# A change to a kernel

A Trainium2 kernel in raw Bass. Each change is traced through the code before it is run; then its result is given, and at the end why.

## The inputs

From the reference program:

~~~python
D_MODEL = 2048
BATCH = 1
SEQ = 256
DEPTH = 1
D_MIX = D_MODEL
D_CONF = D_MIX // 2
D_SC = D_MIX - D_CONF
CONF_KERNEL = 31
SC_KERNEL = 3
D_IN_PROJ = 2 * D_CONF + 3 * D_SC
PEER_HEADS = 8
N_KEYS = 128
N_EXPERTS = N_KEYS * N_KEYS
D_KEY = 256
D_HALF = D_KEY // 2
TOPK_HALF = 16
TOPK = 16
TOKEN_BLOCK = 128
LN_EPS = 1e-5
DEEPNORM_ALPHA = (2.0 * DEPTH) ** 0.25
DEEPNORM_BETA = (8.0 * DEPTH) ** -0.25
kernel_name = 'hybrid_conformer_shortconv_peer_layer'
_drawn_inputs = setup_inputs
def setup_inputs(seed: int = 0) -> dict:
    key = jax.random.key(seed)
    ks = jax.random.split(key, 20)
    f32 = jnp.float32
    L = DEPTH
    def nrm(k, shape, scale):
        return jax.random.normal(k, shape, f32) * scale
    return {
        'x': jax.random.normal(ks[0], (BATCH, SEQ, D_MODEL), f32),
        'w_in': nrm(ks[1], (L, D_MODEL, D_IN_PROJ), D_MODEL ** -0.5),
        'b_in': nrm(ks[2], (L, D_IN_PROJ), 0.02),
        'conf_conv_w': nrm(ks[3], (L, CONF_KERNEL, D_CONF), CONF_KERNEL ** -0.5),
        'conf_conv_b': nrm(ks[4], (L, D_CONF), 0.02),
        'conf_ln_g': 1.0 + nrm(ks[5], (L, D_CONF), 0.02),
        'conf_ln_b': nrm(ks[6], (L, D_CONF), 0.02),
        'sc_conv_w': nrm(ks[7], (L, SC_KERNEL, D_SC), SC_KERNEL ** -0.5),
        'sc_conv_b': nrm(ks[8], (L, D_SC), 0.02),
        'w_out': nrm(ks[9], (L, D_MIX, D_MODEL), D_MIX ** -0.5 * DEEPNORM_BETA),
        'b_out': nrm(ks[10], (L, D_MODEL), 0.02),
        'ln1_g': 1.0 + nrm(ks[11], (L, D_MODEL), 0.02),
        'ln1_b': nrm(ks[12], (L, D_MODEL), 0.02),
        'w_q': nrm(ks[13], (L, D_MODEL, PEER_HEADS * D_KEY), D_MODEL ** -0.5),
        'sub_keys': nrm(ks[14], (L, PEER_HEADS, 2, N_KEYS, D_HALF), D_HALF ** -0.5),
        'peer_u': nrm(ks[15], (L, N_EXPERTS, D_MODEL), D_MODEL ** -0.5),
        'peer_v': nrm(ks[16], (L, N_EXPERTS, D_MODEL), DEEPNORM_BETA),
        'ln2_g': 1.0 + nrm(ks[17], (L, D_MODEL), 0.02),
        'ln2_b': nrm(ks[18], (L, D_MODEL), 0.02),
    }
def setup_inputs(seed=0):
    import zlib
    import numpy as np
    out = dict(_drawn_inputs(seed))
    spreads = {}
    factors = {'conf_ln_g': 2.901, 'conf_ln_b': 3.508, 'sc_conv_b': 2.734, 'ln2_g': 2.826, 'ln2_b': 2.842}
    for name, (base, spread) in spreads.items():
        noise = np.random.default_rng([zlib.crc32(name.encode()), seed]).standard_normal(out[name].shape)
        drawn = base * np.exp(spread * noise) if base else spread * noise
        out[name] = __import__('jax').numpy.asarray(drawn.astype(out[name].dtype))
    for name, factor in factors.items():
        out[name] = (out[name] * factor).astype(out[name].dtype)
    return out
~~~

## The kernel

This version passes the check below. Parts that the changes do not touch are left out, as marked.

~~~python
import concourse.bass as bass
from concourse import mybir
from contextlib import ExitStack
P = 128
T = 256
TB = T // P
D = 2048
KT = D // P
HALF = KT // 2
CONF_TILES = 8
SC_TILES = 8
TAPS = 31
SC_TAPS = 3
HEADS = 8
TOPK = 16
N_KEYS = 128
DCH = 512
NCH = D // DCH
GROUP = 4
GROUPS = N_KEYS // GROUP
# ... lines 21 to 27 stand in the diff
FRACTION = 0x007FFFFF
ONE = 0x3F800000
ALPHA = 2.0 ** 0.25
EPS = 1e-5
RAW = 4
# ... lines 33 to 37 left out
U_OUT = U_SC + 3 * 2 * SC_TILES
U_Q = U_OUT + NCH * HALF
U_UP = U_Q + 2 * 2 * HEADS
U_DOWN = U_UP + 2 * N_KEYS
U_END = U_DOWN + 2 * NCH * GROUPS
# ... lines 43 to 45 left out
U_ROUTED = U_UP + 40
GATE0 = 20
GATE_STEP = 3
COEF0_AT = 122
LAST = 4
G_LAST = GROUPS - LAST
U_LAST = U_DOWN + 2 * NCH * G_LAST
def gate_tile(m):
    return GATE0 + GATE_STEP * m
def gated_tokens(c):
    return BATCH * len([m for m in range(NB) if gate_tile(m) <= c])
def coef_slot(g):
    return g % 2 if g <= G_LAST else 2 + g - G_LAST - 1
def down_unit(g, j):
    if g < G_LAST:
        return U_DOWN + 2 * NCH * g + 2 * j
# ... lines 62 to 69 stand in the diff
PC_LG = PC_CB + CONF_TILES
PC_LB = PC_LG + CONF_TILES
PC_SW = PC_LB + CONF_TILES
PC_SB = PC_SW + SC_TILES * SC_TAPS
PC_END = PC_SB + SC_TILES
def build(nc, x_t, x_nat, w_in, w_out, w_q, u_w, v_w, params, sub_keys, b_out, ln1_g, ln1_b, ln2_g, ln2_b, out):
# ... lines 76 to 79 left out
    u32 = mybir.dt.uint32
# ... lines 81 to 85 left out
    with ctx:
        def sb(name, shape, dt, where=ctx):
            return where.enter_context(nc.sbuf_tensor(name, shape, dt))
        def sem(name):
            return ctx.enter_context(nc.semaphore(name))
# ... lines 91 to 93 left out
        stats = sb("stats", [P, TB, NCH, 6], f32)
# ... lines 95 to 97 left out
        iota_t = sb("iota_t", [P, N_KEYS, INNER], f16)
        tab1 = sb("tab1", [P, T], f16)
        tab2 = sb("tab2", [P, T], f16)
# ... lines 101 to 115 stand in the diff
        early = ExitStack()
        mix_hi = sb("mix_hi", [P, KT, T], f32r, early)
        mix_lo = sb("mix_lo", [P, KT, T], f32r, early)
# ... lines 119 to 133 left out
        iota = sb("iota", [P, P], f32, early)
        ident = sb("ident", [P, P], f32, early)
# ... lines 136 to 154 left out
        sel = sb("sel", [P, 3, TB, HEADS, TOPK], f32, route)
        ssum = sb("ssum", [P, TB, HEADS], f32, route)
        gate = sb("gate", [P, T], f32, route)
        gate_e = sb("gate_e", [P, T], u32, route)
        gate_m = sb("gate_m", [P, T], u32, route)
        gate_r = sb("gate_r", [P, T], f32, route)
        route.close()
        x1_place = ExitStack()
        sb("x1_pad", [P, 112, T], f32, x1_place)
# ... lines 164 to 173 stand in the diff
        def parts_of(u):
# ... lines 175 to 182 stand in the diff
            .rearrange("p (t w e) -> p w e t", t=BATCH, w=PARTS, e=N_KEYS)
        def gate_part(w, e0, e1):
            return gate_psum[:, w, e0:e1, :]
        def tile_pair(c):
            return hid[:, c, :]
# ... lines 188 to 190 left out
        def v_bank(j, b):
            return bank[(2 + 2 * j + b) % 8]
        USED0, GLU0, S0, TAPS0 = 1, 2, 2, 1
        raw_in = [sem(f"raw_in{i}") for i in range(RAW)]
        hi_done = sem("hi_done")
        lo_done = [sem(f"lo_done{i}") for i in range(SPLIT)]
        used = sem("used")
# ... lines 198 to 227 left out
        ln_var = sem("ln_var")
# ... lines 229 to 234 left out
        x1_out = sem("x1_out")
# ... lines 236 to 243 left out
        sel_done = sem("sel_done")
        sel_tr = sem("sel_tr")
        tabs_copied = sem("tabs_copied")
        tabs_done = sem("tabs_done")
        gelu_done = sem("gelu_done")
# ... lines 249 to 253 left out
        g_done = sem("g_done")
# ... lines 255 to 257 left out
        chi_done = sem("chi_done")
        clo_done = sem("clo_done")
        ln2_in = sem("ln2_in")
        ln2_rstd = sem("ln2_rstd")
        neg_done = sem("neg_done")
        normed = sem("normed")
        pool_ln = sem("pool_ln")
# ... lines 265 to 274 stand in the diff
            engine.wait_ge(lo_done[slot], u - slot + SPLIT)
        def vector_takes(u):
            if u < U_CONV:
                return True
            if U_Q <= u < U_ROUTED:
                return False
            return u >= U_ROUTED or u % 2 == 0
        @block.sync
        def _(sp):
            def load(slot, src, u=None):
                if u is not None:
                    wait_lo(sp, u - RAW, slot)
                sp.dma_start(raw[:, slot, :], src).then_inc(raw_in[slot], 16)
            def load_x(c):
                sp.dma_start(xt_raw[:, 4 * c:4 * c + 4, :], x_t[:, 4 * c:4 * c + 4, :]).then_inc(xt_in[c], 16)
# ... lines 290 to 297 left out
            def stream(src, base, first, end):
                with sp.Fori(first // RAW, end // RAW) as i:
                    for s in range(RAW):
                        load(s, src[RAW * i + s], base + RAW * i + s)
            stream(w_in, 0, RAW, 4 * RAW)
            sp.dma_start(acc[:, :, :], x_nat.rearrange("(b p) d -> p b d", p=P)).then_inc(xn_in, 16)
            stream(w_in, 0, 4 * RAW, 7 * RAW)
            sp.dma_start(bo[:, :], b_out.to_broadcast([P, D])).then_inc(bo_in, 16)
            stream(w_in, 0, 7 * RAW, 10 * RAW)
            sp.dma_start(keys[:, :], sub_keys).then_inc(keys_in, 16)
            stream(w_in, 0, 10 * RAW, U_OUT)
            stream(w_out, U_OUT, 0, U_Q - U_OUT)
            for dst, src in ((ln_g, ln1_g), (ln_b, ln1_b)):
                sp.dma_start(dst, src.to_broadcast([P, D])).then_inc(ln1_in, 16)
            stream(w_q, U_Q, 0, 2 * RAW)
            sp.wait_ge(x1_done, TB * NCH)
            sp.dma_start(x1_dram.rearrange("b p d -> p b d"), acc[:, :, :]).then_inc(x1_out, 16)
# ... lines 315 to 328 stand in the diff
                        u = down_unit(g, j) + h
                        load(u % RAW, v_w[2 * NCH * g + 2 * j + h], u)
            for n, (b, d) in enumerate(LN2_VECTOR):
                sp.wait_ge(fin, n + 1)
                sp.dma_start(out[b * P:(b + 1) * P, d * DCH:(d + 1) * DCH],
                             res[:, b, d * DCH:(d + 1) * DCH]).then_inc(out_done, 16)
            sp.wait_ge(out_done, 16 * NCH * TB)
        @block.gpsimd
        def _(pool):
            nc.gpsimd.iota(iota[:, :], [[1, P]], base=0, channel_multiplier=0,
                           allow_small_or_imprecise_dtypes=True).then_inc(iota_done, 1)
# ... lines 340 to 342 left out
            nc.gpsimd.memset(ident[:, :], 0.0).then_inc(pool_done, 1)
# ... lines 344 to 347 left out
            nc.gpsimd.affine_select(out=ident[:, :], in_=ident[:, :], compare_op=ALU.not_equal, fill=1.0,
                                    base=0, pattern=[[-1, P]], channel_multiplier=1).then_inc(pool_done, 1)
            def stream_rest(first, end):
                assert first % RAW == 0 and end % RAW == 0
                with pool.Fori(first // RAW, end // RAW) as i:
                    for s in range(RAW):
                        if not vector_takes(end - RAW + s):
                            pool.wait_ge(hi_done, RAW * i + s + 1)
                            nc.gpsimd.tensor_tensor(w_lo[s][:, :], raw[:, s, :], w_hi[s][:, :].bitcast(f32),
                                                    ALU.subtract).then_inc(lo_done[s], SPLIT)
            first_loop = -(-U_CONV // RAW) * RAW
            for u in range(U_CONV, first_loop):
                if not vector_takes(u):
                    pool.wait_ge(hi_done, u + 1)
                    nc.gpsimd.tensor_tensor(w_lo[u % SPLIT][:, :], raw[:, u % RAW, :],
# ... lines 363 to 369 stand in the diff
                pool.wait_ge(normed, 2 * n + 2)
                nc.gpsimd.tensor_tensor(res[:, b, sl], res[:, b, sl], ln2g[:, sl], ALU.mult).then_inc(pool_ln, 1)
                pool.wait_ge(pool_ln, n + 1)
                nc.gpsimd.tensor_tensor(res[:, b, sl], res[:, b, sl], ln2b[:, sl], ALU.add).then_inc(fin_pool, 1)
        @block.scalar
        def _(act):
# ... lines 376 to 382 stand in the diff
            def x_hi(c):
                act.wait_ge(xt_in[c], 16)
                nc.scalar.activation(xt_hi[:, 4 * c:4 * c + 4, :], xt_raw[:, 4 * c:4 * c + 4, :],
                                     ACT.Copy).then_inc(xhi_done, 1)
            hi(0, 0)
# ... lines 388 to 396 left out
            with act.Fori(0, CONF_TILES // 2) as i:
                for b in range(2):
# ... lines 399 to 402 left out
                    act.wait_ge(used, USED0 + u + 4)
# ... lines 404 to 449 left out
            act.wait_ge(ln_var, 2)
# ... lines 451 to 456 left out
            def scores_out(t):
                act.wait_ge(s_ready, t + 1)
                nc.scalar.activation(s_all[:, t, :], bank[6 + t % 2][:, 0:T], ACT.Copy).then_inc(s_copied, 1)
            for t in range(2 * HEADS):
# ... lines 461 to 464 left out
                act.wait_ge(used, USED0 + u + 2)
                if t >= 2:
                    act.wait_ge(s_ready, t - 1)
                nc.scalar.activation(q_t[t % 2][:, :], bank[4 + t % 2][:, 0:T], ACT.Copy).then_inc(qt_done, 1)
                hi(u + HLEAD + 1, u + HLEAD + 1)
# ... lines 470 to 488 stand in the diff
                    act.wait_ge(g_folded, m)
                nc.scalar.activation(gtmp[:, 0:e, :], gate_part(0, 0, e), ACT.Copy).then_inc(g_copied, 1)
            def coef_hi(g):
                act.wait_ge(g_folded, NB)
                if GROUP * (g + 1) > GATE0:
                    act.wait_ge(hid_done, GROUP * (g + 1) - GATE0)
                if g == 1:
                    act.wait_ge(used, USED0 + U_DOWN)
# ... lines 497 to 505 stand in the diff
                if c == 0:
                    scores_out(2 * HEADS - 1)
                if c == EXP_AT:
                    act.wait_ge(rt_exp_in, 1)
                    nc.scalar.activation(sel[:, 2], sel[:, 2], ACT.Exp).then_inc(rt_exp, 1)
                if c == SEL_AT:
# ... lines 512 to 541 stand in the diff
                    n_normed += 1
            for n, (b, d) in enumerate(LN2_POOL):
                act.wait_ge(fin_pool, n + 1)
                act.dma_start(out[b * P:(b + 1) * P, d * DCH:(d + 1) * DCH],
                              res[:, b, d * DCH:(d + 1) * DCH]).then_inc(out_done, 16)
        @block.vector
        def _(dve):
            tt = nc.vector.tensor_tensor
            ts = nc.vector.tensor_scalar
            stt = nc.vector.scalar_tensor_tensor
            def lo(u, slot_u):
                if vector_takes(slot_u):
                    dve.wait_ge(hi_done, u + 1)
                    hi_w, lo_w = parts_of(slot_u)
                    tt(lo_w[:, :], raw[:, slot_u % RAW, :], hi_w[:, :].bitcast(f32),
                       ALU.subtract).then_inc(lo_done[slot_u % SPLIT], SPLIT)
# ... lines 558 to 561 left out
            for n, (credit, count) in enumerate(credits):
                nc.vector.memset(stats[:, 0, 0, n:n + 1], 0.0).then_inc(credit, count)
# ... lines 564 to 588 left out
            chain = [0]
# ... lines 590 to 595 left out
            def x2_in(b, d):
# ... lines 597 to 601 left out
            def chunk_stats(b, d, added, x_in):
                dve.wait_ge(ln_chain, added)
                return link(nc.vector.bn_stats(stats[:, b, d, :], x_in(b, d)))
            def moments(b):
                dve.wait_ge(ln_chain, chain[0])
                dve.wait_ge(ln_chain, link(nc.vector.bn_aggr(mv[:, b, :],
                                                             stats[:, b, :, :].rearrange("p c s -> p (c s)"))))
                nc.vector.tensor_scalar_add(mv[:, b, 1:2], mv[:, b, 1:2], EPS).then_inc(ln_var, 1)
            def inverse(b, count):
                dve.wait_ge(ln_std, count)
                return link(nc.vector.reciprocal(rstd[:, b, :], rstd[:, b, :]))
# ... lines 613 to 705 left out
            for h in range(2):
                sl = slice(4 * h, 4 * h + 4)
# ... lines 708 to 717 left out
            for d in range(NCH - 1):
# ... lines 719 to 721 left out
                added = [add_chunk(b, d) for b in range(TB)]
# ... lines 723 to 744 left out
            c10 = centre1(1, 0)
            inverse(1, 2)
            c11 = centre1(1, 1)
            scale1(1, 0, c11 - 1)
            c03 = centre1(0, 3)
# ... lines 750 to 752 left out
            c12 = centre1(1, 2)
# ... lines 754 to 819 left out
            def matches(n):
                half, b = decodes[n]
# ... lines 822 to 824 left out
            for n, (half, b) in enumerate(decodes):
                e = eq[n % 2]
                mine = hidx_f[:, b, :, :].rearrange("p (h two) k -> p h two k", two=2)[:, :, half, :]
# ... lines 828 to 867 left out
            def onehot1(m):
                t0 = BATCH * m
# ... lines 870 to 873 left out
                tt(oh1[:, :, :, :], oh1[:, :, :, :], keys_of(gate_p, t0), ALU.mult).then_inc(oh1_done, 1)
            def onehot2(m):
                t0 = BATCH * m
                if m:
                    dve.wait_ge(g_done, m)
                tt(oh2g[:, :, 0, :, :], all_keys, keys_of(tab2, t0), ALU.is_equal).then_inc(oh2_eq, 1)
            def gated(m):
                t0 = BATCH * m
                dve.wait_ge(oh2_eq, m + 1)
                for w in (1, 0):
                    if w == 0:
                        dve.wait_ge(oh2_done, PARTS * m + 1)
                    tt(oh2g[:, :, w, :, :], oh2g[:, :, 0, :, :], keys_of(gate_t[:, w], t0),
                       ALU.mult).then_inc(oh2_done, 1)
            def gates_in(m):
                e = gate_tile(m)
                sl = slice(BATCH * m, BATCH * (m + 1))
                dve.wait_ge(g_copied, 2 * m + 2)
                stt(hid[:, e:N_KEYS, sl], gate_part(1, e, N_KEYS), 1.0 / LOWER, hid[:, e:N_KEYS, sl],
                    ALU.mult, ALU.add).then_inc(g_added, 1)
# ... lines 894 to 912 stand in the diff
            for c in range((U_ROUTED - LEAD - U_UP) // 2, N_KEYS):
                u = U_UP + 2 * c + LEAD
                at = (c - GATE0) % GATE_STEP
                m = (c - GATE0) // GATE_STEP + 1
                if u >= U_ROUTED:
                    lo(u, u)
                if c > GATE0:
                    gate_tile_of(c - 1)
                if c > GATE0 and m < NB and at == 1:
                    onehot1(m)
                if c > GATE0 and m < NB and at == 2:
                    onehot2(m)
                if u + 1 >= U_ROUTED:
                    lo(u + 1, u + 1)
                if c > GATE0 and m < NB and at == 2:
# ... lines 928 to 937 stand in the diff
                if u == U_DOWN:
# ... lines 939 to 953 stand in the diff
                scale(b, d, ln2b[:, :], needs, fin, x2_in, res)
            def rstd_out():
# ... lines 956 to 986 stand in the diff
            def stationary_unit(u, slot_u, half, dst, x_ready=None):
                wait_lo(pe, u, slot_u)
                hi_w, lo_w = w_hi[slot_u % SPLIT], w_lo[slot_u % SPLIT]
                for k in range(HALF):
                    kk = HALF * half + k
                    if x_ready and k % 4 == 0:
                        pe.wait_ge(x_ready, kk // 4 + 1)
                    sl = slice(k * P, (k + 1) * P)
                    st, en = half == 0 and k == 0, half == 1 and k == HALF - 1
# ... lines 996 to 998 left out
                i.then_inc(used, 1)
# ... lines 1000 to 1017 left out
            def out_units(u0, k0, d, first, last):
                whole = not (last and d == NCH - 1)
                for n, blocks in [(n, [0, 1]) for n in range(4)] if whole else [(n, [b]) for b in (0, 1) for n in range(4)]:
                    wait_lo(pe, u0 + n, u0 + n)
                    hi_w, lo_w = w_hi[(u0 + n) % SPLIT], w_lo[(u0 + n) % SPLIT]
                    for k in range(2):
# ... lines 1024 to 1028 left out
                        st, en = first and n == 0 and k == 0, last and n == 3 and k == 1
                        w1, w2 = hi_w[:, k * DCH:(k + 1) * DCH], lo_w[:, k * DCH:(k + 1) * DCH]
                        for b in blocks:
                            a1, a2 = mix_hi[:, kk, b * P:(b + 1) * P], mix_lo[:, kk, b * P:(b + 1) * P]
                            dst = y_banks[d][b][:, :]
# ... lines 1034 to 1062 left out
            def scores(t):
# ... lines 1064 to 1066 left out
                for b in range(TB):
                    i = mm(bank[6 + t % 2][:, b * P:(b + 1) * P], q_t[t % 2][:, b * P:(b + 1) * P],
                           keys[:, N_KEYS * t:N_KEYS * (t + 1)], start=True, stop=True)
                i.then_inc(s_ready, 1)
# ... lines 1071 to 1077 stand in the diff
            for n in range(X1_HALF, TB * NCH):
                transpose_x1(n)
            pe.wait_ge(x1lo_done, 8)
            stationary_unit(U_Q + 1, U_Q + 1, 1, bank[4][:, 0:T])
            for t in range(1, 2 * HEADS):
                u = U_Q + 2 * t
# ... lines 1084 to 1088 left out
            pe.wait_ge(qt_done, 2 * HEADS - 1)
# ... lines 1090 to 1092 left out
            pe.wait_ge(qt_done, 2 * HEADS)
# ... lines 1094 to 1105 left out
            def gate_batch(m):
# ... lines 1107 to 1113 left out
                i.then_inc(g_done, 1)
# ... lines 1115 to 1120 left out
            def gate_round(i, first):
                for r in range(2 * GATE_STEP):
                    m = 2 * i + r // GATE_STEP
                    up(GATE0 + 2 * GATE_STEP * i + r, r, (lambda: gate_batch(m)) if r % GATE_STEP == 0 else None)
            gate_round(0, True)
            with pe.Fori(1, NB // 2) as i:
                gate_round(i, False)
            with pe.Fori((GATE0 + GATE_STEP * NB) // 2, N_KEYS // 2) as i:
                for r in range(2):
                    up(2 * i + r, r)
# ... lines 1131 to 1179 stand in the diff
    import concourse.bacc as _bacc
    from concourse import mybir as _mybir
    from concourse.bass_utils import run_bass_kernel_spmd as _run
# ... lines 1183 to 1191 left out
    v_w = a["peer_v"][0].reshape(N_KEYS, GROUPS, 2, 2, NCH, DCH).transpose(1, 4, 2, 0, 3, 5)
# ... lines 1193 to 1214 left out
    for name, value in laid.items():
        value = _np.ascontiguousarray(value)
        arrays[f"in_{name}_dram"] = value
        args.append(nc.dram_tensor(f"in_{name}_dram", value.shape, _mybir.dt.from_np(value.dtype),
                                   kind="ExternalInput").ap())
    args.append(nc.dram_tensor("out_dram", _OUT_SHAPE[1:], _mybir.dt.float32, kind="ExternalOutput").ap())
# ... lines 1221 to 1223 left out
~~~

## The check

Each version is built for the chip and then run in the instruction-level simulator with its race detector on. The run must end, and the outputs must be finite and agree with the reference within bounds. A version can fail by a data race, a semaphore race, a deadlock, NaN or inf, wrong values, a read of memory that it has not written, or a refusal by the build. The simulator fills memory that was never written with NaN and refuses most reads of bytes that still belong to an earlier tile. The race detector takes semaphore waits and drains, with what follows from them, as order. Queue order serves between TensorE's matmuls and transposes, except in the row-tile case below; on another engine it does not order a compute instruction's write after an earlier compute instruction's read, whatever the distance. It also counts as data races, when nothing orders them, two engines on one PSUM bank and 32-partition quadrant, reads included; two matmuls from different row tiles of one tiling mode into one bank and quadrant; and two Pool instructions in which different Q7 cores both read or both write the same 16 partitions, the cores being counted from each operand's start partition. A wait on an engine's compute instruction covers its earlier compute instructions. Most reads of SBUF or PSUM bytes last written under another tensor's name are refused, padding included.

## Change 1, to the kernel above

~~~diff
--- before.py
+++ after.py
@@ -21,7 +21,16 @@
 BATCH = 8
 INNER = 2
 OUTER = BATCH // INNER
-NB = T // BATCH
+SPARSE = 64
+TD = T - SPARSE
+NB = TD // BATCH
+HALVES = P // SPARSE
+PICKS = HEADS * TOPK // HALVES
+ROWS = 4
+PICKS_IN = 16
+PART_OF_TILE = 6
+STAGE = 16
+STORED = 4
 PARTS = 2
 LOWER = 2.0 ** 11
 EXPONENT = 0x7F800000
@@ -62,8 +71,11 @@
     return U_LAST + 2 * LAST * j + 2 * (g - G_LAST)
 X1_ORDER = [(0, 0), (0, 1), (0, 2), (1, 0), (1, 1), (0, 3), (1, 2), (1, 3)]
 X1_HALF = 5
-LN2_VECTOR = [(0, 0), (0, 1), (0, 2), (0, 3), (1, 0), (1, 1), (1, 2)]
-LN2_POOL = [(1, 3)]
+FOLD_AT = {2: 0, 6: 1}
+LN2_VECTOR = [(1, 0), (1, 1), (0, 0), (0, 1), (0, 2)]
+LN2_POOL = [(1, 2), (1, 3), (0, 3)]
+def pick_unit(k):
+    return U_DOWN + 14 + (U_LAST - U_DOWN - 16) * k // PICKS
 PC_B = 0
 PC_CW = PC_B + 2 * CONF_TILES + 3 * SC_TILES
 PC_CB = PC_CW + CONF_TILES * TAPS
@@ -101,15 +113,16 @@
         gate_p = sb("gate_p", [P, T], bf16)
         gate_t = sb("gate_t", [P, PARTS, T], f16)
         oh1 = sb("oh1", [P, OUTER, N_KEYS, INNER], bf16)
+        def coefs(name, where):
+            return [sb(f"{name}_{part}", [P, GROUP, P], f32r, where) for part in ("hi", "lo", "both")]
         down0 = ExitStack()
-        c_pairs = [[sb("c_hi0", [P, GROUP, T], f32r, down0), sb("c_lo0", [P, GROUP, T], f32r, down0)]]
+        c_sets = [coefs("c0", down0)]
         down0.close()
         gtmp = sb("gtmp", [P, N_KEYS, BATCH], f32)
         oh2g = sb("oh2g", [P, OUTER, PARTS, N_KEYS, INNER], f16)
         down1 = ExitStack()
-        for i in (1, 2):
-            c_pairs.append([sb(f"c_hi{i}", [P, GROUP, T], f32r, down1), sb(f"c_lo{i}", [P, GROUP, T], f32r, down1)])
-        res = sb("res", [P, TB, D], f32, down1)
+        c_sets += [coefs(f"c{i}", down1) for i in (1, 2)]
+        rows_late = [sb(f"rows{i}", [P, D], f32, down1) for i in (2, 3)]
         down1.close()
         xt_hi = sb("xt_hi", [P, KT, T], f32r)
         xt_lo = sb("xt_lo", [P, KT, T], f32r)
@@ -164,10 +177,10 @@
         acc = sb("acc", [P, TB, D], f32, x1_place)
         x1_place.close()
         down2 = ExitStack()
+        res = sb("res", [P, TB, D], f32, down2)
         ln2g = sb("ln2g", [P, D], f32, down2)
         ln2b = sb("ln2b", [P, D], f32, down2)
-        for i in (3, 4):
-            c_pairs.append([sb(f"c_hi{i}", [P, GROUP, T], f32r, down2), sb(f"c_lo{i}", [P, GROUP, T], f32r, down2)])
+        c_sets += [coefs(f"c{i}", down2) for i in (3, 4)]
         tail_hi = [sb(f"tail_hi{i}", [P, HALF * P], f32r, down2) for i in range(SPLIT)]
         tail_lo = [sb(f"tail_lo{i}", [P, HALF * P], f32r, down2) for i in range(SPLIT)]
         down2.close()
@@ -175,8 +188,28 @@
             if isinstance(u, int) and u >= U_END - SPLIT:
                 return tail_hi[u % SPLIT], tail_lo[u % SPLIT]
             return w_hi[u % SPLIT], w_lo[u % SPLIT]
-        hid = sb("hid", [P, N_KEYS, T], f32)
+        hid = sb("hid", [P, N_KEYS, TD], f32)
+        folds = ExitStack()
+        y_part = [[sb(f"y{i}_{part}", [P, DCH], f32r, folds) for part in ("hi", "lo")] for i in range(2)]
+        s_part = [[sb(f"s{i}_{part}", [P, DCH], f32r, folds) for part in ("hi", "lo")] for i in range(2)]
+        folds.close()
+        rows = [sb(f"rows{i}", [P, D], f32) for i in range(2)] + rows_late
+        stage = sb("stage", [P, STAGE, SPARSE], f32)
+        picked = sb("picked", [P, D], f32)
+        sp_sel = sb("sp_sel", [P, 3, PICKS], f32)
+        sp_u = sb("sp_u", [P, 3, PICKS], u32)
+        sp_f = sb("sp_f", [P, 3, PICKS], f32)
+        sp_row = sb("sp_row", [P, 1 + NCH, PICKS], f32)
+        sp_idx = sb("sp_idx", [P, 1 + NCH, PICKS], u32)
+        sp_act = sb("sp_act", [P, PICKS], f32)
+        sp_coef = sb("sp_coef", [P, PICKS], f32)
+        sp_tok = sb("sp_tok", [P, 2], f32)
+        fold_f = sb("fold_f", [P, 3 * SPARSE], f32)
+        fold = sb("fold", [P, 3 * SPARSE], f32r)
         x1_dram = nc.dram_tensor("x1_spill", [TB, P, D], f32, kind="Internal").ap()
+        act_dram = nc.dram_tensor("act_spill", [N_KEYS * N_KEYS * SPARSE, 1], f32, kind="Internal").ap()
+        act_tiles = act_dram.rearrange("(c p t) o -> p c (t o)", c=N_KEYS, p=P, t=SPARSE)
+        v_rows = v_w.rearrange("u p (e c) -> (u p e) c", c=DCH)
         psum = ctx.enter_context(nc.psum_tensor("psum", [P, 8, DCH], f32))
         bank = [psum[:, i, :] for i in range(8)]
         gate_psum = psum[:, 2:6, :].rearrange("p k c -> p (k c)")\
@@ -265,10 +298,25 @@
         fin = sem("fin")
         fin_pool = sem("fin_pool")
         y0_done = sem("y0_done")
-        v0_done = sem("v0_done")
+        v1_done = sem("v1_done")
+        sp_in = sem("sp_in")
+        tok_done = sem("tok_done")
+        sp_chain = sem("sp_chain")
+        idx_done = sem("idx_done")
+        stage_out = sem("stage_out")
+        act_in = [sem(f"act_in{i}") for i in range(PICKS // PICKS_IN)]
+        coef_done = sem("coef_done")
+        rows_in = [sem(f"rows_in{i}") for i in range(ROWS)]
+        picked_done = sem("picked_done")
+        fold_made = sem("fold_made")
+        split_hi = sem("split_hi")
+        split_lo = sem("split_lo")
+        folded = sem("folded")
         out_done = sem("out_done")
         block = ctx.enter_context(nc.Block())
         coef_at = {down_unit(g, 0): g + 1 for g in range(GROUPS - 1)}
+        split_at = {U_LAST + 2 * LAST * (j + 1) + 3: j for j in range(NCH - 2)}
+        split_at[U_LAST + 2 * LAST * (NCH - 1) + 5] = NCH - 2
         PER_HEAD = 2 * 11 + 2 + 12
         def wait_lo(engine, u, slot_u):
             slot = slot_u % SPLIT
@@ -315,14 +363,15 @@
             stream(w_q, U_Q, 2 * RAW, U_UP - U_Q)
             stream(u_w, U_UP, 0, U_DOWN - U_UP)
             stream(v_w, U_DOWN, 0, 2 * RAW)
+            stream(v_w, U_DOWN, 2 * RAW, 16 * RAW)
             sp.wait_ge(x1_out, 16)
-            sp.wait_ge(used, USED0 + U_DOWN)
+            sp.wait_ge(clo_done, 2 * 6)
             sp.dma_start(res[:, :, :], x1_dram.rearrange("b p d -> p b d")).then_inc(res_in, 16)
-            stream(v_w, U_DOWN, 2 * RAW, 16 * RAW)
-            sp.wait_ge(clo_done, 4)
+            stream(v_w, U_DOWN, 16 * RAW, 24 * RAW)
+            sp.wait_ge(clo_done, 2 * 11)
             for dst, src in ((ln2g, ln2_g), (ln2b, ln2_b)):
                 sp.dma_start(dst[:, :], src.to_broadcast([P, D])).then_inc(ln2_in, 16)
-            stream(v_w, U_DOWN, 16 * RAW, U_LAST - U_DOWN)
+            stream(v_w, U_DOWN, 24 * RAW, U_LAST - U_DOWN)
             for j in range(NCH):
                 for g in range(G_LAST, GROUPS):
                     for h in range(2):
@@ -363,7 +412,44 @@
                                             w_hi[u % SPLIT][:, :].bitcast(f32),
                                             ALU.subtract).then_inc(lo_done[u % SPLIT], SPLIT)
             stream_rest(first_loop, U_Q)
+            pool.wait_ge(x1_out, 16)
+            nc.gpsimd.iota(sp_tok[:, 0:1], [[1, 1]], base=0, channel_multiplier=1,
+                           allow_small_or_imprecise_dtypes=True).then_inc(tok_done, 1)
+            nc.gpsimd.memset(fold_f[:, :], 0.0).then_inc(fold_made, 1)
+            pool.wait_ge(fold_made, 1)
+            nc.gpsimd.tensor_tensor(fold_f[:, SPARSE:2 * SPARSE], ident[:, 0:SPARSE], ident[:, SPARSE:P],
+                                    ALU.add).then_inc(fold_made, 1)
+            pool.wait_ge(fold_made, 2)
+            nc.gpsimd.tensor_copy(fold[:, :], fold_f[:, :]).then_inc(fold_made, 1)
             stream_rest(U_Q, U_ROUTED)
+            def gather_rows(k):
+                if k >= ROWS:
+                    pool.wait_ge(picked_done, k - ROWS + 1)
+                elif k >= 2:
+                    pool.wait_ge(used, USED0 + U_DOWN)
+                for j in range(NCH):
+                    nc.gpsimd.indirect_dma_start(
+                        rows[k % ROWS][:, j * DCH:(j + 1) * DCH], None, v_rows,
+                        bass.IndirectOffsetOnAxis(sp_idx[:, 1 + j, k:k + 1], 0)).then_inc(rows_in[k % ROWS], 16)
+            def gather_acts(n):
+                for k in range(PICKS_IN * n, PICKS_IN * (n + 1)):
+                    nc.gpsimd.indirect_dma_start(
+                        sp_act[:, k:k + 1], None, act_dram,
+                        bass.IndirectOffsetOnAxis(sp_idx[:, 0, k:k + 1], 0)).then_inc(act_in[n], 16)
+            pool.wait_ge(idx_done, 1)
+            pool.wait_ge(sel_tr, 1)
+            for k in range(2):
+                gather_rows(k)
+            pool.wait_ge(stage_out, 16 * (N_KEYS // STORED))
+            gather_acts(0)
+            for k in range(2, ROWS):
+                gather_rows(k)
+            for n in range(1, PICKS // PICKS_IN):
+                gather_acts(n)
+                for k in range(ROWS + 8 * (n - 1), ROWS + 8 * n):
+                    gather_rows(k)
+            for k in range(ROWS + 8 * (PICKS // PICKS_IN - 1), PICKS):
+                gather_rows(k)
             pool.wait_ge(ln2_in, 32)
             for n, (b, d) in enumerate(LN2_POOL):
                 sl = slice(d * DCH, (d + 1) * DCH)
@@ -376,7 +462,7 @@
             def hi(u, slot_u):
                 act.wait_ge(raw_in[slot_u % RAW], 16 // RAW * (u - slot_u % RAW) + 16)
                 if isinstance(u, int) and u >= U_END - SPLIT:
-                    act.wait_ge(clo_done, 16)
+                    act.wait_ge(clo_done, 2 * 26)
                 elif not isinstance(u, int) or u >= SPLIT:
                     act.wait_ge(used, USED0 + u - (SPLIT - 1))
                 nc.scalar.activation(parts_of(slot_u)[0][:, :], raw[:, slot_u % RAW, :], ACT.Copy).then_inc(hi_done, 1)
@@ -470,19 +556,32 @@
             def gelu(c):
                 n = gated_tokens(c)
                 act.wait_ge(used, USED0 + U_UP + 2 * c + 2)
-                parts = [(hid[:, c, n:T], n, T)] if n < T else []
+                if c == 0:
+                    act.wait_ge(x1_out, 16)
+                if c >= STAGE and c % STORED == 0:
+                    act.wait_ge(stage_out, 16 * ((c - STAGE) // STORED + 1))
+                parts = [(stage[:, c % STAGE, :], TD, T)]
+                if n < TD:
+                    parts.append((hid[:, c, n:TD], n, TD))
                 if n:
                     if c - 2 >= GATE0:
                         act.wait_ge(hid_done, c - 1 - GATE0)
                     parts.append((bank[6 + c % 2][:, 0:n], 0, n))
-                for k, (dst, t0, t1) in enumerate(parts):
+                for dst, t0, t1 in parts:
                     i = nc.scalar.activation(dst, bank[c % 2][:, t0:t1], ACT.Gelu)
-                    i.then_inc(gelu_done, 2 // len(parts))
+                    i.then_inc(gelu_done, PART_OF_TILE // len(parts))
+            def acts_out(c):
+                c0 = c - STORED + 1
+                act.wait_ge(gelu_done, PART_OF_TILE * (c + 1))
+                if c0:
+                    act.wait_ge(stage_out, 16 * (c0 // STORED))
+                act.dma_start(act_tiles[:, c0:c0 + STORED, :], stage[:, c0 % STAGE:c0 % STAGE + STORED, :])\
+                    .then_inc(stage_out, 16)
             def gates_out(m):
                 e = gate_tile(m)
                 act.wait_ge(g_done, m + 1)
                 if m == 0:
-                    act.wait_ge(x1_out, 16)
+                    act.wait_ge(sp_in, 32)
                 nc.scalar.activation(hid[:, e:N_KEYS, BATCH * m:BATCH * (m + 1)], gate_part(0, e, N_KEYS), ACT.Copy)\
                     .then_inc(g_copied, 1)
                 if m:
@@ -497,9 +596,13 @@
                 elif 2 <= g <= G_LAST:
                     act.wait_ge(used, USED0 + down_unit(g - 2, NCH - 1) + 2)
                 elif g > G_LAST:
-                    act.wait_ge(clo_done, 8)
-                nc.scalar.activation(c_pairs[coef_slot(g)][0][:, :, :], hid[:, GROUP * g:GROUP * (g + 1), :], ACT.Copy)\
-                    .then_inc(chi_done, 1)
+                    act.wait_ge(clo_done, 2 * 15)
+                hi_c, _, both_c = c_sets[coef_slot(g)]
+                mine = slice(GROUP * g, GROUP * (g + 1))
+                if g == 0:
+                    act.wait_ge(g_done, NB)
+                nc.scalar.activation(hi_c[:, :, :], hid[:, mine, 0:P], ACT.Copy).then_inc(chi_done, 1)
+                nc.scalar.activation(both_c[:, :, 0:TD - P], hid[:, mine, P:TD], ACT.Copy).then_inc(chi_done, 1)
             for c in range(N_KEYS):
                 u = U_UP + 2 * c
                 hi(u + HLEAD, u + HLEAD)
@@ -512,30 +615,52 @@
                     act.wait_ge(sel_tr, 1)
                     nc.scalar.activation(gate[:, :], bank[6][:, 0:T], ACT.Copy).then_inc(tabs_copied, 1)
                     nc.scalar.activation(tab2[:, :], bank[5][:, 0:T], ACT.Copy).then_inc(tabs_copied, 1)
+                    act.wait_ge(sel_done, 1)
+                    for half in range(HALVES):
+                        act.dma_start(sp_sel[half * SPARSE:(half + 1) * SPARSE, :, :],
+                                      sel[P - SPARSE:P, :, TB - 1, half * HEADS // HALVES:(half + 1) * HEADS // HALVES, :]
+                                      .rearrange("p w h k -> p w (h k)")).then_inc(sp_in, 16)
                 for m in range(NB):
                     if gate_tile(m) == c:
                         gates_out(m)
                 hi(u + HLEAD + 1, u + HLEAD + 1)
                 gelu(c)
+                if c % STORED == STORED - 1:
+                    acts_out(c)
                 if c == COEF0_AT:
                     coef_hi(0)
+            def split_high(j):
+                if j == 0:
+                    act.wait_ge(picked_done, PICKS)
+                if j >= 2:
+                    act.wait_ge(folded, j - 1)
+                if j < NCH - 1:
+                    act.wait_ge(used, USED0 + U_LAST + 2 * LAST * (j + 1))
+                else:
+                    act.wait_ge(v1_done, 1)
+                nc.scalar.activation(y_part[j % 2][0][:, :], v_bank(j, 1), ACT.Copy).then_inc(split_hi, 1)
+                nc.scalar.activation(s_part[j % 2][0][:, :], picked[:, j * DCH:(j + 1) * DCH], ACT.Copy)\
+                    .then_inc(split_hi, 1)
             for u in range(U_DOWN, U_END):
                 if u + HLEAD < U_END:
                     hi(u + HLEAD, u + HLEAD)
                 if u in coef_at:
                     coef_hi(coef_at[u])
+                if u in split_at:
+                    split_high(split_at[u])
+            split_high(NCH - 1)
             n_normed = 0
-            for b in range(TB):
-                act.wait_ge(ln_var, TB + b + 1)
+            for turn, b in enumerate((1, 0)):
+                act.wait_ge(ln_var, TB + turn + 1)
                 nc.scalar.activation(rstd[:, b, :], mv[:, b, 1:2], ACT.Sqrt).then_inc(ln_std, 1)
                 nc.scalar.activation(neg_mean[:, b, :], mv[:, b, 0:1], ACT.Copy, scale=-1.0).then_inc(neg_done, 1)
-                act.wait_ge(neg_done, b + 1)
+                act.wait_ge(neg_done, turn + 1)
                 mine = [d for block, d in LN2_POOL if block == b]
                 for d in mine:
                     nc.scalar.activation(res[:, b, d * DCH:(d + 1) * DCH], v_bank(d, b),
                                          ACT.Identity, bias=neg_mean[:, b, :]).then_inc(normed, 1)
                     n_normed += 1
-                    act.wait_ge(ln2_rstd, b + 1)
+                    act.wait_ge(ln2_rstd, turn + 1)
                     act.wait_ge(normed, n_normed)
                     nc.scalar.activation(res[:, b, d * DCH:(d + 1) * DCH], res[:, b, d * DCH:(d + 1) * DCH],
                                          ACT.Copy, scale=rstd[:, b, :]).then_inc(normed, 1)
@@ -894,19 +1019,72 @@
                 stt(gtmp[:, 0:e, :], gate_part(1, 0, e), 1.0 / LOWER, gtmp[:, 0:e, :],
                     ALU.mult, ALU.add).then_inc(g_added, 1)
                 dve.wait_ge(g_added, 2 * m + 2)
-                dve.wait_ge(gelu_done, 2 * e)
+                dve.wait_ge(gelu_done, PART_OF_TILE * e)
                 tt(hid[:, 0:e, sl], hid[:, 0:e, sl], gtmp[:, 0:e, :], ALU.mult).then_inc(g_folded, 1)
             def gate_tile_of(c):
                 n = gated_tokens(c)
-                dve.wait_ge(gelu_done, 2 * c + 2)
+                dve.wait_ge(gelu_done, PART_OF_TILE * (c + 1))
                 tt(hid[:, c, 0:n], bank[6 + c % 2][:, 0:n], hid[:, c, 0:n], ALU.mult).then_inc(hid_done, 1)
             def coef_lo(g):
-                hi_c, lo_c = c_pairs[coef_slot(g)]
-                dve.wait_ge(chi_done, g + 1)
-                if g == 0:
-                    dve.wait_ge(g_done, NB)
-                tt(lo_c[:, :, :], hid[:, GROUP * g:GROUP * (g + 1), :], hi_c[:, :, :].bitcast(f32),
+                hi_c, lo_c, both_c = c_sets[coef_slot(g)]
+                mine = slice(GROUP * g, GROUP * (g + 1))
+                dve.wait_ge(chi_done, 2 * g + 2)
+                tt(lo_c[:, :, :], hid[:, mine, 0:P], hi_c[:, :, :].bitcast(f32), ALU.subtract).then_inc(clo_done, 1)
+                tt(both_c[:, :, TD - P:P], hid[:, mine, P:TD], both_c[:, :, 0:TD - P].bitcast(f32),
                    ALU.subtract).then_inc(clo_done, 1)
+            def selections():
+                n = [0]
+                def then(i):
+                    n[0] += 1
+                    i.then_inc(sp_chain, 1)
+                dve.wait_ge(sp_in, 32)
+                dve.wait_ge(tok_done, 1)
+                then(nc.vector.tensor_copy(sp_u[:, 0, :], sp_sel[:, 1, :]))
+                then(ts(sp_tok[:, 1:2], sp_tok[:, 0:1], float(SPARSE), -float(SPARSE), ALU.is_ge, ALU.mult))
+                dve.wait_ge(sp_chain, n[0])
+                then(tt(sp_tok[:, 0:1], sp_tok[:, 0:1], sp_tok[:, 1:2], ALU.add))
+                then(nc.vector.tensor_single_scalar(sp_u[:, 1, :], sp_u[:, 0, :], 1, ALU.bitwise_and))
+                then(nc.vector.tensor_single_scalar(sp_u[:, 2, :], sp_u[:, 0, :], 2, ALU.bitwise_and))
+                dve.wait_ge(sp_chain, n[0])
+                then(nc.vector.tensor_single_scalar(sp_u[:, 0, :], sp_u[:, 0, :], N_KEYS - GROUP, ALU.bitwise_and))
+                dve.wait_ge(sp_chain, n[0])
+                then(nc.vector.tensor_copy(sp_f[:, :, :], sp_u[:, :, :]))
+                dve.wait_ge(sp_chain, n[0])
+                then(stt(sp_row[:, 1, :], sp_f[:, 0, :], float(2 * NCH * 2 * P // GROUP), sp_f[:, 1, :],
+                         ALU.mult, ALU.add))
+                then(stt(sp_row[:, 0, :], sp_sel[:, 1, :], float(P * SPARSE), sp_tok[:, 0:1].to_broadcast([P, PICKS]),
+                         ALU.mult, ALU.add))
+                dve.wait_ge(sp_chain, n[0])
+                then(stt(sp_row[:, 1, :], sp_f[:, 2, :], float(P), sp_row[:, 1, :], ALU.mult, ALU.add))
+                then(stt(sp_row[:, 0, :], sp_sel[:, 0, :], float(SPARSE), sp_row[:, 0, :], ALU.mult, ALU.add))
+                dve.wait_ge(sp_chain, n[0])
+                then(stt(sp_row[:, 1, :], sp_sel[:, 0, :], 2.0, sp_row[:, 1, :], ALU.mult, ALU.add))
+                dve.wait_ge(sp_chain, n[0])
+                for j in range(1, NCH):
+                    then(nc.vector.tensor_scalar_add(sp_row[:, 1 + j, :], sp_row[:, 1, :], float(2 * 2 * P * j)))
+                dve.wait_ge(sp_chain, n[0])
+                nc.vector.tensor_copy(sp_idx[:, :, :], sp_row[:, :, :]).then_inc(idx_done, 1)
+            def pick_coefs(n):
+                sl = slice(PICKS_IN * n, PICKS_IN * (n + 1))
+                dve.wait_ge(act_in[n], 16 * PICKS_IN)
+                tt(sp_coef[:, sl], sp_act[:, sl], sp_sel[:, 2, sl], ALU.mult).then_inc(coef_done, 1)
+            def pick(k):
+                if k % PICKS_IN == 0:
+                    pick_coefs(k // PICKS_IN)
+                dve.wait_ge(coef_done, k // PICKS_IN + 1)
+                dve.wait_ge(rows_in[k % ROWS], 16 * NCH * (k // ROWS + 1))
+                if k == 0:
+                    i = ts(picked[:, :], rows[0][:, :], sp_coef[:, 0:1], None, ALU.mult)
+                else:
+                    dve.wait_ge(picked_done, k)
+                    i = stt(picked[:, :], rows[k % ROWS][:, :], sp_coef[:, k:k + 1], picked[:, :], ALU.mult, ALU.add)
+                i.then_inc(picked_done, 1)
+            def split_low(j):
+                dve.wait_ge(split_hi, 2 * j + 2)
+                tt(y_part[j % 2][1][:, :], v_bank(j, 1), y_part[j % 2][0][:, :].bitcast(f32),
+                   ALU.subtract).then_inc(split_lo, 1)
+                tt(s_part[j % 2][1][:, :], picked[:, j * DCH:(j + 1) * DCH], s_part[j % 2][0][:, :].bitcast(f32),
+                   ALU.subtract).then_inc(split_lo, 1)
             onehot1(0)
             onehot2(0)
             gated(0)
@@ -928,10 +1106,15 @@
                     gated(m)
                 if c >= GATE0 and at == 0 and m - 1 < NB:
                     gates_in(m - 1)
+                if c == GATE0 + 4:
+                    selections()
                 if c == COEF0_AT:
                     coef_lo(0)
             def add_down(b, d):
                 return link(stt(x2_in(b, d), columns(res, b, d), ALPHA, x2_in(b, d), ALU.mult, ALU.add))
+            def add_folded(d):
+                dve.wait_ge(folded, d + 1)
+                chunk_stats(1, d, add_down(1, d), x2_in)
             for u in range(U_DOWN, U_END):
                 if u + LEAD < U_END:
                     lo(u + LEAD, u + LEAD)
@@ -939,15 +1122,21 @@
                     gate_tile_of(N_KEYS - 1)
                 if u in coef_at:
                     coef_lo(coef_at[u])
+                for k in range(PICKS):
+                    if pick_unit(k) == u:
+                        pick(k)
+                if u in split_at and u < U_END - 2 * LAST:
+                    split_low(split_at[u])
                 j, n = (u - U_LAST) // (2 * LAST), (u - U_LAST) % (2 * LAST)
-                if u >= U_LAST and j >= 1 and n < 2 * TB:
+                if u >= U_LAST and 1 <= j < NCH - 1 and n < 2:
+                    dve.wait_ge(used, USED0 + U_LAST + 2 * LAST * j)
                     if n == 0:
-                        dve.wait_ge(used, USED0 + u)
                         dve.wait_ge(res_in, 16)
-                    if n < TB:
-                        added = add_down(n, j - 1)
+                        added = add_down(0, j - 1)
                     else:
-                        chunk_stats(n - TB, j - 1, chain[0], x2_in)
+                        chunk_stats(0, j - 1, chain[0], x2_in)
+                if u >= U_LAST and j == 2 and n == 5:
+                    add_folded(0)
             def centre2(b, d):
                 return centre(b, d, ln2g[:, :], x2_in)
             def scale2(b, d, needs):
@@ -956,31 +1145,31 @@
                 dve.wait_ge(ln_chain, chain[0])
                 nc.vector.memset(stats[:, 0, 0, 0:1], 0.0).then_inc(ln2_rstd, 1)
             d = NCH - 1
-            dve.wait_ge(v0_done, 1)
+            add_folded(1)
+            split_low(2)
+            chunk_stats(0, 2, add_down(0, 2), x2_in)
+            split_low(3)
+            add_folded(2)
+            add_folded(3)
+            moments(1)
+            dve.wait_ge(ln2_in, 32)
+            c10 = centre2(1, 0)
+            inverse(1, TB + 1)
+            rstd_out()
+            c11 = centre2(1, 1)
+            scale2(1, 0, c10 + 1)
+            scale2(1, 1, c11)
+            dve.wait_ge(used, USED0 + U_END)
             chunk_stats(0, d, add_down(0, d), x2_in)
             moments(0)
-            dve.wait_ge(ln2_in, 32)
             c00 = centre2(0, 0)
-            inverse(0, TB + 1)
+            inverse(0, TB + 2)
             rstd_out()
             c01 = centre2(0, 1)
             scale2(0, 0, c00 + 1)
             c02 = centre2(0, 2)
             scale2(0, 1, c01)
-            c03 = centre2(0, 3)
             scale2(0, 2, c02)
-            scale2(0, 3, c03)
-            dve.wait_ge(used, USED0 + U_END)
-            chunk_stats(1, d, add_down(1, d), x2_in)
-            moments(1)
-            c10 = centre2(1, 0)
-            inverse(1, TB + 2)
-            rstd_out()
-            c11 = centre2(1, 1)
-            scale2(1, 0, c10 + 1)
-            c12 = centre2(1, 2)
-            scale2(1, 1, c11)
-            scale2(1, 2, c12)
         @block.tensor
         def _(pe):
             mm = nc.tensor.matmul
@@ -1071,7 +1260,7 @@
             def up_half(c, h, c_ring):
                 u = U_UP + 2 * c + h
                 if h == 0 and not (isinstance(c, int) and c < 2):
-                    pe.wait_ge(gelu_done, 2 * c - 2)
+                    pe.wait_ge(gelu_done, PART_OF_TILE * (c - 1))
                 stationary_unit(u, U_UP + 2 * c_ring + h, h, bank[c_ring % 2][:, 0:T])
             pe.wait_ge(x1lo_done, X1_HALF)
             stationary_unit(U_Q, U_Q, 0, bank[4][:, 0:T])
@@ -1131,49 +1320,67 @@
             def down(u, ur, j, h, pair, blocks, first=False, last=False):
                 wait_lo(pe, u, ur)
                 hi_w, lo_w = parts_of(ur)
+                hi_c, lo_c, both_c = pair
                 for e in range(2):
                     w1, w2 = hi_w[:, e * DCH:(e + 1) * DCH], lo_w[:, e * DCH:(e + 1) * DCH]
-                    for b in blocks:
-                        a1 = pair[0][:, 2 * h + e, b * P:(b + 1) * P]
-                        a2 = pair[1][:, 2 * h + e, b * P:(b + 1) * P]
-                        mm(v_bank(j, b), a1, w1, start=first and h == 0 and e == 0, stop=False)
-                        mm(v_bank(j, b), a1, w2, start=False, stop=False)
-                        i = mm(v_bank(j, b), a2, w1, start=False, stop=last and h == 1 and e == 1)
+                    st, en = first and h == 0 and e == 0, last and h == 1 and e == 1
+                    n = 2 * h + e
+                    if 0 in blocks:
+                        mm(v_bank(j, 0), hi_c[:, n, :], w1, start=st, stop=False)
+                        mm(v_bank(j, 0), hi_c[:, n, :], w2, start=False, stop=False)
+                        i = mm(v_bank(j, 0), lo_c[:, n, :], w1, start=False, stop=en)
+                    if 1 in blocks:
+                        mm(v_bank(j, 1), both_c[:, n, :], w1, start=st, stop=False)
+                        i = mm(v_bank(j, 1), both_c[:, n, :], w2, start=False, stop=en)
                 return i
             def group(g, slot, first=False):
-                pe.wait_ge(clo_done, g + 1)
+                pe.wait_ge(clo_done, 2 * g + 2)
                 for j in range(NCH):
                     if first and j == 0:
                         pe.wait_ge(g_added, 2 * NB)
                     if first and j == 2:
                         pe.wait_ge(hid_done, N_KEYS - GATE0)
                     if first and j == 3:
-                        pe.wait_ge(gelu_done, 2 * N_KEYS)
+                        pe.wait_ge(gelu_done, PART_OF_TILE * N_KEYS)
                     for h in range(2):
                         n = 2 * j + h
-                        down(U_DOWN + 2 * NCH * g + n, U_DOWN + n, j, h, c_pairs[slot], [0, 1], first)\
+                        down(U_DOWN + 2 * NCH * g + n, U_DOWN + n, j, h, c_sets[slot], [0, 1], first)\
                             .then_inc(used, 1)
             group(0, 0, True)
             with pe.Fori(0, (G_LAST - 2) // 2) as p:
                 for b in range(2):
                     group(2 * p + 1 + b, 1 - b)
             group(G_LAST - 1, 1)
+            def fold_chunk(j):
+                pe.wait_ge(split_lo, 2 * j + 2)
+                dense, sparse = fold[:, SPARSE:3 * SPARSE], fold[:, 0:2 * SPARSE]
+                mm(v_bank(j, 1), dense, y_part[j % 2][0][:, :], start=True, stop=False)
+                mm(v_bank(j, 1), dense, y_part[j % 2][1][:, :], start=False, stop=False)
+                mm(v_bank(j, 1), sparse, s_part[j % 2][0][:, :], start=False, stop=False)
+                mm(v_bank(j, 1), sparse, s_part[j % 2][1][:, :], start=False, stop=True).then_inc(folded, 1)
+            pe.wait_ge(fold_made, 3)
             for j in range(NCH - 1):
                 for g in range(G_LAST, GROUPS):
                     if j == 0:
-                        pe.wait_ge(clo_done, g + 1)
+                        pe.wait_ge(clo_done, 2 * g + 2)
                     for h in range(2):
                         u = down_unit(g, j) + h
-                        down(u, u, j, h, c_pairs[coef_slot(g)], [0, 1], False, g == GROUPS - 1).then_inc(used, 1)
-            for b in range(TB):
+                        down(u, u, j, h, c_sets[coef_slot(g)], [0, 1], False, g == GROUPS - 1).then_inc(used, 1)
+                        if j == NCH - 2 and 2 * (g - G_LAST) + h in FOLD_AT:
+                            fold_chunk(FOLD_AT[2 * (g - G_LAST) + h])
+            for b in (1, 0):
                 for g in range(G_LAST, GROUPS):
                     for h in range(2):
                         u = down_unit(g, NCH - 1) + h
-                        i = down(u, u, NCH - 1, h, c_pairs[coef_slot(g)], [b], False, g == GROUPS - 1)
-                        if b:
+                        i = down(u, u, NCH - 1, h, c_sets[coef_slot(g)], [b], False, g == GROUPS - 1)
+                        if not b:
                             i.then_inc(used, 1)
-                if b == 0:
-                    i.then_inc(v0_done, 1)
+                            if (g, h) == (G_LAST + 1, 1):
+                                fold_chunk(2)
+                            if (g, h) == (G_LAST + 3, 0):
+                                fold_chunk(3)
+                if b:
+                    i.then_inc(v1_done, 1)
 _OUT_SHAPE = (1, T, D)
 def kernel(**inputs):
     import numpy as _np
~~~

### Trace

1. Hunks in order.
 - Constants: SPARSE=64, TD=192, NB=24, PICKS=64, PART_OF_TILE=6, ROWS=4, STAGE=16, STORED=4. `LN2_VECTOR`/`LN2_POOL` are reordered and divided differently, and `pick_unit` is new.
 - SBUF: `c_pairs` become `c_sets` of three [P,4,128] tiles. `rows_late` go in down1 and `res` moves to down2. `hid` shrinks to 192 tokens. `y_part`/`s_part` lie over `rows`, and `stage`, `picked`, `sp_*`, `fold_f`, `fold` follow.
 - DRAM: `act_dram`, and `v_rows` as a view of `v_w`.
 - Semaphores: `sp_in`, `tok_done`, `sp_chain`, `idx_done`, `stage_out`, `act_in`, `coef_done`, `rows_in`, `picked_done`, `fold_made`, `split_hi`, `split_lo`, `folded`, `v1_done`.
 - Sync: the `res` load and ln2 loads move later, with new `clo_done` thresholds.
 - Pool: a wait on `x1_out`, then iota, the fold matrix, and after the lo work the indirect gathers.
 - ACT: gelu parts, `acts_out`, the `sp_sel` DMAs, split coefficients, `split_high`.
 - DVE: `selections`, `pick`, `split_low`, a new tail order.
 - PE: three-part `down`, `fold_chunk`, and the last column run for b=1 then b=0.

2. Overlay thresholds. One group of `hid` is now 4*192*4 = 3072 bytes. down2 holds `res` to 16384, ln2g/ln2b to 32768, c3/c4 to 45056, then the tails. 16384/3072 rounds up to 6, matching `clo_done, 2 * 6`. 32768 gives 11 and 45056 gives 15, both matching. The old thresholds (8 groups, then 16, of 4096 bytes) imply SPLIT=4 and 32768 bytes of tails. The new end is 77824, which gives 26 and matches `2 * 26`. These close.

3. Bytes after `hid`, counted from its base. It ends at 98304, rows0/rows1 end at 114688, `stage` at 118784, `picked` at 126976, and the small tiles run to about 133.9K. `acc` was at 114688 to 131072 (x1_pad is 112*1024), so `stage` lies over `acc`. Gelu's first write there follows `if c == 0: act.wait_ge(x1_out, 16)`, which closes that overlay.

4. Space. Growth over the old end is about 2848 bytes, or 24 fewer if nothing is rounded up after `sp_tok`. Visible tensors before `hid` are iota_t/tabs/gates 3072, oh1 2048, gtmp and oh2g 8192, xt 32768, making 46080. The raw and w rings, if declared at their used sizes, add 49152. With `hid` the old total is at least 226304, and the new one is close to 229376, which is 224 KiB. The declarations at lines 91 to 97 are partly left out, and so is the setup that decides how much is reserved. The total cannot be settled, so a refusal remains a possibility only.

5. Gelu counts. For c<20 there are two parts (stage, hid), 3 each. For partly gated c there are three, 2 each. When n=192 there are two, 3 each. Every tile adds 6, and `PART_OF_TILE * (c - 1)` on PE matches. For `stage_out`, c=16 waits for 16, which is the first stored block, and each `acts_out` waits for the previous DMA. This closes.

6. Indices. `v_w` is transposed to (g, j, h, p, e, c), so a row is ((8g+2j+h)*128+p)*2+e. The code has (s1&124)*512, (s1&2)*128, s1&1, 2*s0 and 512j. Activation index: s1*8192 + s0*64 + token, matching "(c p t)". Values stay below 2^24. This closes.

7. The new Pool block. Between two existing calls stands:
`stream_rest(first_loop, U_Q)`
`pool.wait_ge(x1_out, 16)`
... fold matrix ...
`stream_rest(U_Q, U_ROUTED)`.
Question: can `x1_out` reach 16 before Pool has done any low part from U_Q on?
The only increment is on Sync: `sp.dma_start(x1_dram..., acc[:, :, :]).then_inc(x1_out, 16)`. Program order before it is `stream(w_q, U_Q, 0, 2 * RAW)` and then `sp.wait_ge(x1_done, TB * NCH)`.

8. That stream by hand, with RAW=4. The loop `sp.Fori(first // RAW, end // RAW)` runs i=0 and i=1. At i=0 it loads U_Q..U_Q+3, and `load` first does `wait_lo(sp, u - RAW, slot)`, so it waits for the low parts of U_Q-4..U_Q-1. Those belong to the earlier range and can be met. At i=1, s=0, u=U_Q+4, so the wait is for unit U_Q in slot 0: `engine.wait_ge(lo_done[slot], u - slot + SPLIT)`, value U_Q+4.
U_Q is a multiple of 4, as the assertion in `stream_rest` demands. Each unit adds SPLIT=4 to its slot's semaphore. After unit U_Q-4 the semaphore `lo_done[0]` stands at U_Q, and it reaches U_Q+4 only when the low part of unit U_Q completes.

9. Who produces unit U_Q's low part? `vector_takes` returns False for `U_Q <= u < U_ROUTED`, and `lo` on DVE emits nothing in that case. In `stream_rest(U_Q, U_ROUTED)` the test `vector_takes(end - RAW + s)` is False for all four s, so Pool does every unit there. That loop stands after `pool.wait_ge(x1_out, 16)`. Some DVE lines are left out, but the printed `lo` carries the guard, and a second producer would double the count.

10. Cycle: Sync at the load of U_Q+4 waits for `lo_done[0]` from Pool. Pool waits for `x1_out`. The DMA that increments `x1_out` comes after that load in Sync's own stream. No speed of any engine changes this. Before the change Pool went straight from one `stream_rest` to the next, so Sync's wait was met by Pool's low part, made once the raw data and ACT's high part were there.

11. A second loop may run through PE. `stationary_unit(U_Q, ...)` waits for `lo_done` and stands before `transpose_x1(n)` for n from 5. Whether DVE finishes `x1_done` without those transposes depends on lines left out. Step 10 does not need it.

12. Remaining places. `fold_made` reaches 3 before PE's fold. The `y_part` and `s_part` tiles over rows0/rows1 are written after `picked_done, PICKS`. `rows_late` over xt wait for `used` at U_DOWN. `sp_in` counts 2*16 = 32. The b=1 partial sum is read after `v1_done` or the column's last `used`, and it is rewritten only after `split_lo`. None of these fails earlier than step 10.

13. Weighing. The cycle in step 10 is certain on every schedule and is met before routing starts. Only a build refusal over space, from step 4, would precede it, and that rests on unseen lines. The forecast is a deadlock: Sync stuck on `lo_done[0]` for U_Q, Pool stuck on `x1_out`.

Verdict before the run: it deadlocks (chance of passing: 3 in 100).

### Result

The version was refused by the build.

~~~text
AssertionError: ran out of SBUF while allocating tensor fold_f (dt.float32[128, 192]); need 768B, have 312B (base=229032, top=229344)
  line 1428, in kernel: build(nc, *args)
  line 207, in build: fold_f = sb("fold_f", [P, 3 * SPARSE], f32)
  line 100, in sb: return where.enter_context(nc.sbuf_tensor(name, shape, dt))
~~~

## Trying a fix

The message: `fold_f` needs 768 bytes, 312 remain between 229032 and 229344. `fold` needs 768 more, so the new declarations overrun by at least 1224. Step 4 left this open. From `hid` on, the sizes sum to 132360 before `fold_f`, putting the base of `hid` at 96672 and the limit 132672 above it. A repair can let short-lived tiles share bytes: `sp_act`/`sp_coef` follow `sp_u`, and `sp_f` follows `fold_f`. The build also hid step 10's deadlock, set off by `pool.wait_ge(x1_out, 16)`. By step 3 `acc` ends at 131072, so `fold_f`, `fold` and `sp_tok` placed above that need no such wait. Moving the block later instead would rest on how long `ident` lives, in left-out lines.

~~~diff
--- before.py
+++ after.py
@@ -198,13 +198,17 @@
         picked = sb("picked", [P, D], f32)
         sp_sel = sb("sp_sel", [P, 3, PICKS], f32)
-        sp_u = sb("sp_u", [P, 3, PICKS], u32)
-        sp_f = sb("sp_f", [P, 3, PICKS], f32)
         sp_row = sb("sp_row", [P, 1 + NCH, PICKS], f32)
         sp_idx = sb("sp_idx", [P, 1 + NCH, PICKS], u32)
-        sp_act = sb("sp_act", [P, PICKS], f32)
-        sp_coef = sb("sp_coef", [P, PICKS], f32)
+        picks = ExitStack()
+        sp_act = sb("sp_act", [P, PICKS], f32, picks)
+        sp_coef = sb("sp_coef", [P, PICKS], f32, picks)
+        picks.close()
+        sp_u = sb("sp_u", [P, 3, PICKS], u32)
+        making = ExitStack()
+        fold_f = sb("fold_f", [P, 3 * SPARSE], f32, making)
+        making.close()
+        sp_f = sb("sp_f", [P, 3, PICKS], f32)
+        fold = sb("fold", [P, 3 * SPARSE], f32r)
         sp_tok = sb("sp_tok", [P, 2], f32)
-        fold_f = sb("fold_f", [P, 3 * SPARSE], f32)
-        fold = sb("fold", [P, 3 * SPARSE], f32r)
         x1_dram = nc.dram_tensor("x1_spill", [TB, P, D], f32, kind="Internal").ap()
         act_dram = nc.dram_tensor("act_spill", [N_KEYS * N_KEYS * SPARSE, 1], f32, kind="Internal").ap()
@@ -413,7 +417,4 @@
                                             ALU.subtract).then_inc(lo_done[u % SPLIT], SPLIT)
             stream_rest(first_loop, U_Q)
-            pool.wait_ge(x1_out, 16)
-            nc.gpsimd.iota(sp_tok[:, 0:1], [[1, 1]], base=0, channel_multiplier=1,
-                           allow_small_or_imprecise_dtypes=True).then_inc(tok_done, 1)
             nc.gpsimd.memset(fold_f[:, :], 0.0).then_inc(fold_made, 1)
             pool.wait_ge(fold_made, 1)
@@ -422,4 +423,6 @@
             pool.wait_ge(fold_made, 2)
             nc.gpsimd.tensor_copy(fold[:, :], fold_f[:, :]).then_inc(fold_made, 1)
+            nc.gpsimd.iota(sp_tok[:, 0:1], [[1, 1]], base=0, channel_multiplier=1,
+                           allow_small_or_imprecise_dtypes=True).then_inc(tok_done, 1)
             stream_rest(U_Q, U_ROUTED)
             def gather_rows(k):
~~~

The last tile should end at 229288, 56 bytes under the limit. `fold_f` starts at 131072 above `hid`, clear of `acc`. The iota now follows the copy, so the wait on `tok_done` orders `sp_f` after `fold_f`; `idx_done` orders the gathers into `sp_act` after `sp_u`. Pool no longer waits for `x1_out`, which opens step 10's cycle. The risk is a left-out tile above `acc`, or a fault in the untested gathers and folds. A pass is more likely than not. Chance of passing: 68 in 100.

The patched version produced NaN or inf.

~~~text
NonfiniteError: mv has 128 nan elements, 100%
~~~

### A second try, on top of the first

The first try's two faults are gone: the version builds and ends without a deadlock. Another one that they hid now shows. The message names `mv`, with 128 nan elements, 100%, one per partition, and neither `res` nor a bank, so the statistics are the likely source. `rstd_out` signals `ln2_rstd` by a memset of `stats[:, 0, 0, 0:1]`. The old tail called it first after `moments(0)`, when block 0's statistics were spent. The change puts block 1 first: `chunk_stats(0, 0, ...)` has filled that element, `rstd_out()` after `inverse(1, TB + 1)` zeroes it, and `moments(0)` then aggregates it. A repair that keeps this memset with one destination needs an element dead at both calls. Block 1's is: `moments(1)` precedes both. Keeping the memset avoids a new signal.

~~~diff
--- before.py
+++ after.py
@@ -1147,5 +1147,5 @@
             def rstd_out():
                 dve.wait_ge(ln_chain, chain[0])
-                nc.vector.memset(stats[:, 0, 0, 0:1], 0.0).then_inc(ln2_rstd, 1)
+                nc.vector.memset(stats[:, 1, 0, 0:1], 0.0).then_inc(ln2_rstd, 1)
             d = NCH - 1
             add_folded(1)
~~~

Block 0's statistics now reach `moments(0)` whole, and block 1's are overwritten only after `moments(1)` has waited for its aggregate. Counts of `ln2_rstd` and the space total stay the same. The remaining risk is that the NaN came from somewhere else, such as a fold operand, or that the comparison with the reference finds a wrong gathered row or chunk. The clobbered element is plain in the code and fits the name, so a pass is likely. Chance of passing: 80 in 100.

The patched version passed the check.

The last run confirms the patch, which was not run on a chip. It cures the overflow, the wait cycle and the overwritten statistics, gives up no part of the change and adds no wait; moving the iota only makes the existing wait on `tok_done` cover the work on `fold_f`. The last two runs differ only in the `rstd_out` memset, so they isolate that hunk. The parts of the first try were not tested apart. "builds and ends without a deadlock" claims too much: the first try's run reported NaN in `mv`, and only the last run shows an end. That nothing else lies above `acc` rests on left-out lines.

## Why change 1 failed

The deciding rule is the allocator's limit, given by the message. The Trainium skill's SBUF page gives 224 KiB active per partition, and the limit is 32 bytes below that. Before the change the layout was protected by its size: the old `hid` and the old `acc` overlay both ended at 131072 bytes from `hid`'s base, with 1600 free, and the change adds 2848 in all.

Two more rules decide what the build hid. A wait needs an increment that does not itself depend on work standing behind the wait. Before the change Pool went from one `stream_rest` to the next with no wait on `x1_out` between them.

A write made only to carry a semaphore increment needs a destination whose present value no later read needs. While block 0 was finished first, `stats[:, 0, 0, 0:1]` met that rule. With block 1 first it does not, because `moments(0)` has yet to read it.

On a chip. The build refuses this version, so no program exists and nothing reaches a chip.

The trace in hindsight. Step 4 went wrong. It had the sum almost complete, then ended "The total cannot be settled". Its own floor, 226304 + 2824, is 229128. The printed `stats` adds 2·4·6·4 = 192, giving 229320. `mv`, `rstd` and `neg_mean`, as indexed in printed code, need at least 32 more, giving 229352. That passes 229344 by 8 bytes but is 24 under 229376, so the printed lines alone did not prove the refusal; with so little left and tensors still unseen, they made it likely. The sum assumes rings at their used sizes and the four-slot split inferred in step 2. The growth of 2848 counts 24 bytes between `sp_tok` and `fold_f`, which base=229032, the end of `sp_tok`, does not yet include.

Step 13 went wrong in the weighing. It granted that a build refusal would come first, but it set that aside as resting on unseen lines and forecast the deadlock. The cycle of steps 7 to 10 follows from the code, but no run showed it, since the first try removed the wait together with the overflow. The patched version keeps the fold block where it was and drops `pool.wait_ge(x1_out, 16)`.

Step 12 missed `rstd_out`, whose memset of `stats[:, 0, 0, 0:1]` now runs for block 1 before `moments(0)` reads block 0's statistics. The first try's run ended in NaN in `mv`, and moving that memset to block 1's element was enough for a pass.

To carry over. When a change adds long-lived SBUF tensors to a nearly full layout, add every printed tensor in bytes, the small statistics and parameter tiles included, and weigh that total before any runtime fault, since a refusal comes first. Where lines or the exact limit are unseen and only a few bytes remain, count a refusal as likely. When it also reorders a tail, check every write that only carries a signal against the reads that now come after it and still need the old value.
